# A change to a kernel

A Trainium2 kernel in raw Bass. Each change is traced through the code before it is run; then its result is given, and at the end why.

## The inputs

From the reference program:

~~~python
D_MODEL = 1024
BATCH = 1
SEQ = 512
DEPTH = 2
CHUNK = 64
D_MIX = D_MODEL
HEAD_DIM = 64
N_Q_HEADS = 8
N_KV_HEADS = 2
GQA_GROUP = N_Q_HEADS // N_KV_HEADS
D_ATTN = N_Q_HEADS * HEAD_DIM
D_KV = N_KV_HEADS * HEAD_DIM
WINDOW = 128
WINDOW_CHUNKS = WINDOW // CHUNK
ROPE_THETA = 10000.0
D_LRU = D_MIX - D_ATTN
LRU_BLOCKS = 8
LRU_BLOCK_DIM = D_LRU // LRU_BLOCKS
LRU_CONV_WIDTH = 4
LRU_C = 8.0
D_IN_PROJ = D_ATTN + 2 * D_KV + 2 * D_LRU
D_FF = 3 * D_MODEL
FFN_CONV_WIDTH = 3
N_MOD = 6
NORM_EPS = 1e-6
MASK_VALUE = -1e30
kernel_name = "hybrid_swa_sink_rglru_convffn_sandwich_adaln"
~~~

The reference program's inputs, by name, type and shape:

~~~text
x: float32 [1, 512, 1024]
c: float32 [1, 1024]
positions: int32 [1, 512]
ada_w: float32 [2, 1024, 6144]
ada_b: float32 [2, 6144]
mix_pre_g: float32 [2, 1024]
mix_post_g: float32 [2, 1024]
w_in: float32 [2, 1024, 1792]
attn_sinks: float32 [2, 8]
lru_conv_w: float32 [2, 4, 512]
lru_conv_b: float32 [2, 512]
lru_w_a: float32 [2, 8, 64, 64]
lru_b_a: float32 [2, 512]
lru_w_x: float32 [2, 8, 64, 64]
lru_b_x: float32 [2, 512]
lru_lambda: float32 [2, 512]
grp_g_attn: float32 [2, 512]
grp_g_lru: float32 [2, 512]
w_out: float32 [2, 1024, 1024]
ffn_pre_g: float32 [2, 1024]
ffn_post_g: float32 [2, 1024]
ffn_w_up: float32 [2, 1024, 6144]
ffn_conv_w: float32 [2, 3, 6144]
ffn_conv_b: float32 [2, 6144]
ffn_w_down: float32 [2, 3072, 1024]
~~~

## The kernel

This version passes the check below. Parts that the changes do not touch are left out, as marked.

~~~python
import numpy as np
import concourse.bass as bass
from concourse import mybir
from contextlib import ExitStack
P = 128
DEPTH, SEQ, D = 2, 512, 1024
CHUNK, HD, NQ, NKV = 64, 64, 8, 2
D_ATTN, D_LRU = 512, 512
DFF = 3072
EPS = 1e-6
MASK = -1e30
THETA = 10000.0
KT = D // P
AT, LT = D_ATTN // P, D_LRU // P
QT = SEQ // P
PAIRS = DFF // P
GROUPS = PAIRS // KT
PROJ = ["k"] + ["q"] * AT + ["v"] + ["x"] * LT + ["g"] * LT
NPROJ = len(PROJ)
NOUT = KT
GSTEP = 3 * KT
NCH = NPROJ + NOUT + GROUPS * GSTEP
# ... lines 23 to 57 left out
GRP = 6
SLOTS_W = 6
PE_SHIFT = (0, 2, 4, 6)
SLAB = GRP * P
HALF = SEQ // 2
BACK = 2
def build(nc, A):
# ... lines 65 to 67 left out
    with ctx:
# ... lines 69 to 81 left out
        mH = sb("mH", [P, KT, SEQ], fp32r)
        mL = sb("mL", [P, KT, SEQ], fp32r)
# ... lines 84 to 90 left out
        hH = sb("hH", [P, KT, SEQ], fp32r)
        hL = sb("hL", [P, KT, SEQ], fp32r)
# ... lines 93 to 102 left out
        ones = sb("ones", [P, P])
# ... lines 104 to 122 left out
        def bank(b, n=1):
            return ps[:, b * SEQ:(b + n) * SEQ]
# ... lines 125 to 139 left out
        xsq = [Rf[:, 0:4 * HALF], Rf[:, 4 * HALF:8 * HALF]]
# ... lines 141 to 146 left out
        RING = [n for n in range(DEPTH * NCH) if n not in SIDE]
        def ring_next(n, ahead):
            at_ = RING.index(n) + ahead
            return RING[at_] if at_ < len(RING) else None
# ... lines 151 to 170 left out
        def block_pair(n, kt):
            if n < GRP:
                at_ = slice(kt * SLAB + n * P, kt * SLAB + (n + 1) * P)
# ... lines 174 to 199 left out
        w_in = [sem(f"w_in{i}") for i in range(SLOTS_W)]
# ... lines 201 to 222 left out
        x_half, xsq_ready, x_summed = sem("x_half"), sem("xsq_ready"), sem("x_summed")
        x_cols, x_sd, x_rs, x_rb = sem("x_cols"), sem("x_sd"), sem("x_rs"), sem("x_rb")
# ... lines 225 to 249 left out
        def pair_done(l, stage, h, i):
            if h == 0:
                return half_done, halves_before(l, stage) + i + 1
            first = [0, NPROJ, FFN0, NCH - GRP][stage]
# ... lines 254 to 258 left out
        STAT_BANK = [0, 4]
        POST_BANK = [1, 7]
        X_BANK = [6, 7]
        def norm_half(l, k, h):
            return 2 * (2 * l + k) + h + 1
# ... lines 264 to 282 left out
        FIRST_X = PROJ.index("x")
        FIRST_G = NPROJ - LT
# ... lines 285 to 294 left out
        for _g in range(GROUPS):
            for _p in range(GRP // 2 if _g == 0 else 0, KT):
                _n = 2 if _g == 0 and _p < GRP else 1
# ... lines 298 to 302 left out
        assert _u == DEPTH * NMOD * KT, _u
        UNIT0 = 2 * KT - len(PE_SHIFT)
        IN_UNITS = range(2 * KT, 3 * KT)
        LATE_UNITS = range(3 * KT, DEPTH * NMOD * KT)
        def unit_slot(u):
            return u % 2 if u in IN_UNITS else 2 + u % 3
# ... lines 309 to 313 left out
        def _(sp):
# ... lines 315 to 329 left out
            def refill(n):
                if n is None:
                    return
                if n < 2 * GRP:
                    sp.wait_ge(*[(group_kt, 2), (group_kt, 3), (group_kt, 4), (group_kt, 6),
                                 (chunk_done, GRP), (chunk_done, GRP)][slot(n)])
                else:
                    sp.wait_ge(chunk_done, ring_next(n, -SLOTS_W) + 1)
# ... lines 338 to 344 left out
            for n in range(GRP, GRP + 4):
                refill(n)
            sp.wait_ge(ada_used, 9)
            ada_fill(IN_UNITS[0])
            ada_fill(IN_UNITS[1])
            for n in range(GRP + 4, 2 * GRP):
                refill(n)
            for l in range(DEPTH):
                for i in range(NCH):
                    if l == 0 and i < GRP:
                        continue
                    if l * NCH + i not in SIDE:
                        refill(ring_next(l * NCH + i, SLOTS_W))
                    if i in (NPROJ - 1, NCH - KT - 1):
                        first = l * NCH + (NPROJ + NOUT if i == NPROJ - 1 else NCH) - 2
                        sp.wait_ge(chunk_done, l * NCH + i + 1)
                        load(first)
                        load(first + 1)
# ... lines 363 to 372 stand in the diff
                            unit_refill(u, u - 2)
                        sp.wait_ge(o_mm, QT)
                        for u in LATE_UNITS[:3]:
                            ada_fill(u)
# ... lines 377 to 382 left out
            for h in range(2):
                for q in range(2):
                    sp.wait_ge(x_half, 2 * (norm_half(DEPTH - 1, 1, h) - 1) + q + 1)
# ... lines 386 to 389 left out
        def _(pool):
# ... lines 391 to 397 left out
            const(ones[:, :], 1.0)
# ... lines 399 to 406 left out
            def link(ins):
                W.mark(ins)
                pool.wait_ge(pool_self, W.n)
            pool.wait_ge(sin_ready, 2)
            link(GTS(sinT[:, :], sinT[:, :], sign, 0.0, ALU.mult, ALU.add))
            link(GTT(cosT[:, :], cosT[:, :], cosT[:, :], ALU.mult))
# ... lines 413 to 416 left out
            link(GTT(s2, s2, s1, ALU.mult))
            link(GTT(s1, s2, s2, ALU.mult))
            link(GTS(s3, s1, 1.0 / 17, 1.0 / 15, ALU.mult, ALU.add))
            for k in range(13, 0, -2):
                link(GTT(s3, s3, s1, ALU.mult))
                link(GTS(s3, s3, 1.0 / k, 1.0, ALU.add, ALU.mult))
            link(GTT(s3, s3, s2, ALU.mult))
            link(GTS(s1, lam, -0.5, 0.0, ALU.mult, ALU.max))
            link(GTT(s3, s3, s1, ALU.add))
            link(GTS(spl[:, :, :], s3, 8.0, 0.0, ALU.mult, ALU.add))
# ... lines 427 to 429 left out
        def _(act):
# ... lines 431 to 433 left out
            def split_step(n):
                if n is None or n >= DEPTH * NCH:
                    return
                act.wait_ge(*landed(n))
                nc.scalar.activation(high_of(n), raw_of(n), ACT.Copy).then_inc(w_hi, 1)
# ... lines 439 to 448 left out
            def post_root(l, k, h):
                at_ = slice(2 * h, 2 * h + 2)
                if k == 0:
                    act.wait_ge(var_ready, 2 * l + h + 1)
                    nc.scalar.activation(sdp[:, at_], var4[:, at_], ACT.Sqrt).then_inc(post_sd, 1)
                else:
                    act.wait_ge(post_cols, norm_half(l, k, h))
                    nc.scalar.activation(sdp[:, at_], bank(STAT_BANK[h])[:, 0:2], ACT.Sqrt, bias=eps,
                                         scale=1.0 / D).then_inc(post_sd, 1)
            def x_squares(l, k, h, q):
                act.wait_ge(x_half, 2 * (norm_half(l, k, h) - 1) + q + 1)
                nc.scalar.activation(xsq[q].rearrange("p (j t) -> p j t", j=4), x4[:, 4 * q:4 * q + 4, part_of(h)],
                                     ACT.Square).then_inc(xsq_ready, 1)
            def x_root(l, k, h):
                act.wait_ge(x_cols, norm_half(l, k, h))
# ... lines 464 to 473 left out
            nc.scalar.activation(nil[:, :], ones[:, :], ACT.Copy, scale=0.0).then_inc(nil_ready, 1)
# ... lines 475 to 502 left out
            def in_swaps(l, h, i):
# ... lines 504 to 510 left out
                if i == 2:
                    if h == 0:
                        act.wait_ge(v_pad, l + 1)
                    nc.scalar.activation(vT[:, CHUNK + h * HALF:CHUNK + (h + 1) * HALF],
                                         pair_bank(h, i)[:, HALF:2 * HALF], ACT.Copy).then_inc(v_copied, 1)
# ... lines 516 to 520 left out
            for l in range(DEPTH):
                B = l * NCH
                par_l = par[:, l, :]
                def x_bias(j):
                    act.wait_ge(chunk_done, B + FIRST_X + j + 1)
                    nc.scalar.activation(xc[:, j, :], bank(in_bank(FIRST_X + j)), ACT.Identity, bias=pcol(l, "lcb", j),
                                         scale=pcol(l, "lcw", (CONVW - 1) * LT + j)).then_inc(x_base, 1)
                def gate_out(j):
                    act.wait_ge(chunk_done, B + FIRST_G + j + 1)
                    act.wait_ge(gated_ready, l * LT + j + 1)
                    if j < LT - 1:
                        nc.scalar.activation(xc[:, j, :], bank(in_bank(FIRST_G + j)), ACT.Copy).then_inc(g_copied, 1)
# ... lines 533 to 582 left out
                def lru_high(j):
                    act.wait_ge(lru_tmp, lru_no(l, j))
                    nc.scalar.activation(mH[:, AT + j, :], yt(AT + j), ACT.Copy).then_inc(lru_hi, 1)
# ... lines 586 to 733 left out
                U0 = B + FFN0
# ... lines 735 to 740 left out
                split_step(U0)
                x_squares(l, 0, 0, 1)
                split_step(U0 + 1)
                out_evict(1, 2)
                split_step(U0 + 2)
                split_step(U0 + 3)
# ... lines 747 to 755 left out
                split_step(U0 + 4)
                hi_half(l, 0, 0, 6)
                hi_half(l, 0, 0, 7)
                split_step(U0 + 5)
# ... lines 760 to 779 left out
                if l + 1 < DEPTH:
                    act.dma_start(gw[:, :, :], A["gw"][l + 1]).then_inc(gw_in, 16)
                for p in range(3):
                    pair_base(1, p)
                    for c in range(2 * p, 2 * p + 2):
                        if c:
                            split_step(ring_next(U0 + c, SLOTS_W - 1))
                    pair_gelu(1, p)
                    pair_high(1, p)
                for g in range(GROUPS):
                    for c in range(GRP if g == 0 else 0, 2 * KT):
# ... lines 791 to 797 left out
                                                 ACT.Gelu_apprx_tanh).then_inc(f_gelu, 1)
                        act.wait_ge(chunk_done, n + 1)
                        col = g * KT + p + (c % 2) * PAIRS
                        nc.scalar.activation(
# ... lines 802 to 811 stand in the diff
                        split_step(ring_next(B + down_no(g, j), SLOTS_W - 1))
                fetch_sqrt()
                D0 = B + down_no(GROUPS - 1, 0)
                N0 = B + NCH
                act.wait_ge(dn_read, dn_no(l, GROUPS - 1, 0))
                nc.scalar.activation(sum_full, yt(0), ACT.Square)
                split_step(D0 + 5)
                act.wait_ge(dn_read, dn_no(l, GROUPS - 1, 1))
                square(l, 1, 0, yt(1))
                split_step(D0 + 6)
                split_step(D0 + 7)
# ... lines 823 to 832 left out
                split_step(N0)
                down_squares(0, 0)
                split_step(N0 + 1)
# ... lines 836 to 838 left out
                if l == DEPTH - 1:
# ... lines 840 to 844 left out
                split_step(N0 + 2)
                x_squares(l, 1, 0, 0)
                split_step(N0 + 3)
# ... lines 848 to 858 left out
                split_step(N0 + 4)
                hi_half(l, 1, 0, 6)
                hi_half(l, 1, 0, 7)
                split_step(N0 + 5)
# ... lines 863 to 876 left out
                split_step(N0 + 6)
                split_step(N0 + 7)
                in_swaps(l + 1, 1, 2)
        @block.vector
        def _(dve):
            V = Tally(dve_self)
            TT, TS, STT = nc.vector.tensor_tensor, nc.vector.tensor_scalar, nc.vector.scalar_tensor_tensor
            def self_wait():
                dve.wait_ge(dve_self, V.n)
            def link(ins):
                V.mark(ins)
                self_wait()
            def lo_chunk(n):
                if n is None or n >= DEPTH * NCH:
                    return
                dve.wait_ge(w_hi, w_no(n))
                TT(low_of(n), raw_of(n), high_of(n).bitcast(fp32), ALU.subtract).then_inc(w_lo, 1)
# ... lines 894 to 903 left out
            def mod_unit(u):
                seg, kt = divmod(u, KT)
                dve.wait_ge(ada_in[unit_slot(u)], unit_fill(u) * 16)
                dot_unit(ada_slots[unit_slot(u)], seg, kt)
                if kt == KT - 1:
                    dve.wait_ge(ada_used, used)
                    link(TT(mod[:, seg, :], mod[:, seg, :], bias_col(seg), ALU.add))
            def factors(l, which):
# ... lines 912 to 914 left out
                if which % 2 == 0:
                    link(STT(out=fac[:, l, which, :], in0=m, scalar=1.0, in1=g, op0=ALU.add, op1=ALU.mult))
                else:
                    link(TT(fac[:, l, which, :], m, g, ALU.mult))
            def add_square(l, k, s, h):
                dve.wait_ge(sq_ready, add_no(l, k, s))
                TT(sum_of[h], sum_of[h], sqb[add_no(l, k, s) % 2], ALU.add).then_inc(sq_used, 1)
                dve.wait_ge(sq_used, add_no(l, k, s))
            def post_variance(l, h):
                dve.wait_ge(post_cols, norm_half(l, 0, h))
                at_ = slice(2 * h, 2 * h + 2)
                STT(out=var4[:, at_], in0=bank(STAT_BANK[h])[:, 0:2], scalar=1.0 / D, in1=eps_a[:, at_],
                    op0=ALU.mult, op1=ALU.add).then_inc(var_ready, 1)
            def post_recip(l, k, h):
                dve.wait_ge(post_sd, norm_half(l, k, h))
                at_ = slice(2 * h, 2 * h + 2)
                nc.vector.reciprocal(rsp[:, at_], sdp[:, at_]).then_inc(post_rs, 1)
            def x_update(l, k, h, q):
                dve.wait_ge(post_rb, norm_half(l, k, h))
                if k == 0:
                    dve.wait_ge(out_copied, l * KT + 4 * h + 4)
                for j in range(4 * q, 4 * q + 4):
                    V.mark(STT(out=yt(j)[:, part_of(h)], in0=yt(j)[:, part_of(h)], scalar=fac[:, l, 2 * k + 1, j:j + 1],
                               in1=bank(POST_BANK[h])[:, 0:HALF], op0=ALU.mult, op1=ALU.mult))
# ... lines 939 to 948 stand in the diff
                nc.vector.reciprocal(rsx[:, at_], sdx[:, at_]).then_inc(x_rs, 1)
            def tmp_half(l, k, h, j):
                gains = fac[:, l, 2, :] if k == 0 else fac[:, l + 1, 0, :]
                dve.wait_ge(x_rb, norm_half(l, k, h))
                dve.wait_ge(x_half, 2 * (norm_half(l, k, h) - 1) + j // 4 + 1)
                STT(out=yt(j)[:, part_of(h)], in0=xt(j)[:, part_of(h)], scalar=gains[:, j:j + 1],
                    in1=bank(X_BANK[h])[:, 0:HALF], op0=ALU.mult, op1=ALU.mult).then_inc(tmp_ready, 1)
            def lo_half(l, k, h, j):
                bias = mod[:, l * NMOD + 3, :] if k == 0 else mod[:, (l + 1) * NMOD, :]
                dve.wait_ge(hi_ready, h_ready(l, k, h, j))
                STT(out=hL[:, j, part_of(h)], in0=yt(j)[:, part_of(h)], scalar=bias[:, j:j + 1],
                    in1=hi_of(hL)[:, j, part_of(h)], op0=ALU.add, op1=ALU.subtract).then_inc(lo_ready, 1)
            def hi_of(dst):
                return (hH if dst is hL else mH)[:, :, :].bitcast(fp32)
            dve.wait_ge(early_in, 48)
            dve.wait_ge(c_exp, 1)
            link(TS(ctmp, ctmp, 1.0, None, ALU.add))
            link(nc.vector.reciprocal(ctmp, ctmp))
            TT(csil, craw, ctmp, ALU.mult).then_inc(csil_ready, 1)
            ang, turns = R[:, 0, :], R[:, 1, :]
            link(nc.vector.tensor_copy(R[:, 2, :], sq[:, :].bitcast(i32)))
            link(TS(ang, R[:, 2, :], freq, None, ALU.mult))
            for unit in (COARSE, 1.0):
                link(TS(turns, ang, 1.0 / (TWO_PI * unit), ROUND_MAGIC, ALU.mult, ALU.add))
                link(TS(turns, turns, ROUND_MAGIC, None, ALU.subtract))
                for piece in PI_PARTS:
                    link(STT(out=ang, in0=turns, scalar=-piece * unit, in1=ang, op0=ALU.mult, op1=ALU.add))
            PI = 3.1415925
            TS(ang, ang, PI, -PI, ALU.min, ALU.max).then_inc(ang_ready, 1)
            for h in range(1, 4):
                dve.wait_ge(presq_ready, h + 1)
                TT(scr[:, :], scr[:, :], presq[h], ALU.add).then_inc(presq_used, 1)
                dve.wait_ge(presq_used, h)
            TT(ssq, scr[:, 0:SEQ], scr[:, SEQ:2 * SEQ], ALU.add).then_inc(ssq_ready, 1)
            dve.wait_ge(params_in, 16)
            gain_pre = par[:, 0, COLS["mix_pre"]:COLS["mix_pre"] + KT]
            link(STT(out=gain1, in0=bias_col(1), scalar=1.0, in1=gain_pre, op0=ALU.add, op1=ALU.mult))
# ... lines 986 to 988 left out
            for kt in range(KT):
# ... lines 990 to 1002 left out
                TT(mod[:, 0, kt:kt + 1], sums, bias_col(0, kt, 1), ALU.add).then_inc(shift_ready, 1)
# ... lines 1004 to 1009 left out
                TT(slab_of(wL, kt), slab_of(raw, kt), slab_of(wH, kt).bitcast(fp32), ALU.subtract).then_inc(slab_lo, 1)
                dve.wait_ge(shift_ready, kt + 1)
                dve.wait_ge(hi_ready, kt + 1)
                STT(out=hL[:, kt, :], in0=rt(kt), scalar=mod[:, 0, kt:kt + 1], in1=hi_of(hL)[:, kt, :],
# ... lines 1014 to 1018 left out
            def rope(l, h, i):
# ... lines 1020 to 1029 left out
                if i == 0:
                    TT(kd[:, CHUNK + h * HALF:CHUNK + (h + 1) * HALF], t1[:, 0:HALF], t2[:, 0:HALF], ALU.add)
                    TT(yt(0)[:, part_of(h)], t1[:, HALF:], t2[:, HALF:], ALU.add).then_inc(rope_done, 1)
                else:
                    first = 2 * i - 1
                    TT(y4[:, first:first + wide, part_of(h)], both(t1), both(t2), ALU.add).then_inc(rope_done, 1)
            for l in range(DEPTH):
                B = l * NCH
# ... lines 1038 to 1062 left out
                def normalise(t):
# ... lines 1064 to 1070 left out
                    TT(sc, sc, bc(d8), ALU.mult).then_inc(p_ready, 1)
# ... lines 1072 to 1076 left out
                def taps(j):
                    acc = bank(in_bank(FIRST_X + j))
                    dve.wait_ge(x_base, l * LT + j + 1)
                    for k in range(CONVW - 2, -1, -1):
# ... lines 1081 to 1084 left out
                        if k:
                            link(ins)
                    ins.then_inc(taps_done, 1)
                def drives(j):
                    dve.wait_ge(aT_ready, l * LT + j + 1)
                    link(STT(out=R[:, j, :], in0=Adec[:, j, :], scalar=1.0, in1=R[:, j, :],
                             op0=ALU.add, op1=ALU.mult))
                    link(TS(Adec[:, j, :], R[:, j, :], -1.0, 1.0, ALU.mult, ALU.add))
                    STT(out=R[:, j, :], in0=Adec[:, j, :], scalar=1.0, in1=R[:, j, :],
                        op0=ALU.add, op1=ALU.mult).then_inc(b2_ready, 1)
                def gated(j):
                    dve.wait_ge(sig_done, l * LT + j + 1)
                    TT(I[:, j, :], I[:, j, :], xc[:, j, :], ALU.mult).then_inc(gated_ready, 1)
                def drive(j):
                    dve.wait_ge(root_ready, l + 1)
                    dve.wait_ge(gated_ready, l * LT + j + 1)
                    TT(I[:, j, :], I[:, j, :], R[:, j, :], ALU.mult).then_inc(drive_ready, 1)
# ... lines 1102 to 1105 left out
                def product(j):
# ... lines 1107 to 1111 left out
                    TT(yt(AT + j), yt(AT + j), xc[:, j, :], ALU.mult).then_inc(l_ready, 1)
                def lru_sum(j):
                    dve.wait_ge(lsq_ready, l * LT + j + 1)
                    link(TT(I[:, 0, :], I[:, 0, :], I[:, j, :], ALU.add))
                def attn_low(t):
                    dve.wait_ge(attn_hi, l * QT + t + 1)
                    at_ = slice(t * P, (t + 1) * P)
                    for j in range(AT):
                        last = STT(out=mL[:, j, at_], in0=bank(O_BANK)[:, j * P:(j + 1) * P], scalar=pcol(l, "g_attn", j),
                                   in1=mH[:, j, at_].bitcast(fp32), op0=ALU.mult, op1=ALU.subtract)
                    last.then_inc(attn_lo, 1)
                O0 = B + NPROJ
                if l == 0:
                    dve.wait_ge(rope_ready, 1)
                    nc.vector.memset(vT[:, 0:CHUNK], 0.0).then_inc(v_pad, 1)
                    mod_unit(IN_UNITS[0])
# ... lines 1128 to 1133 left out
                    rope(0, 1, 0)
                    softmax(0)
                    taps(0)
                    lo_chunk(B + 10)
                    rope(0, 1, 1)
# ... lines 1139 to 1144 stand in the diff
                    gated(0)
                    taps(2)
                    lo_chunk(B + 13)
                    taps(3)
                    lo_chunk(O0)
                    drives(0)
                    normalise(1)
                    softmax(2)
                    lo_chunk(O0 + 1)
                    attn_low(0)
                    out_squares(0)
# ... lines 1156 to 1162 stand in the diff
                    attn_low(1)
                    drives(1)
                    gated(3)
                    drives(2)
                    mod_unit(IN_UNITS[3])
# ... lines 1168 to 1173 left out
                    mod_unit(IN_UNITS[4])
                    lo_chunk(O0 + 4)
                    drive(0)
                    mod_unit(IN_UNITS[5])
                    drive(1)
                    lo_chunk(O0 + 5)
                    mod_unit(IN_UNITS[6])
                    drive(2)
                    mod_unit(IN_UNITS[7])
# ... lines 1183 to 1258 left out
                TT(ratio, sd8[:, 0:QT], rs8[:, QT:2 * QT], ALU.mult).then_inc(rs_ready, 1)
# ... lines 1260 to 1265 left out
                def lru_low(j):
                    dve.wait_ge(lru_hi, lru_no(l, j))
                    TT(mL[:, AT + j, :], yt(AT + j), mH[:, AT + j, :].bitcast(fp32), ALU.subtract).then_inc(lru_lo, 1)
# ... lines 1269 to 1279 left out
                def pair_taps(h, p):
                    dve.wait_ge(p_base, l * 6 + 3 * h + p + 1)
                    at_ = h * HALF
                    for back in (1, BACK):
                        for c in (2 * p, 2 * p + 1):
                            col = p + (c % 2) * PAIRS
                            w = pcol(l, "fcw", (2 - back) * 2 * PAIRS + col)
                            buf, acc = R[:, c % 4, :], pair_bank(h, p)[:, (c % 2) * HALF:(c % 2 + 1) * HALF]
                            if h:
                                V.mark(STT(out=buf[:, at_:at_ + back], in0=edge[:, c, BACK - back:BACK], scalar=w,
                                           in1=buf[:, at_:at_ + back], op0=ALU.mult, op1=ALU.add))
                            ins = STT(out=buf[:, at_ + back:at_ + HALF], in0=acc[:, 0:HALF - back], scalar=w,
                                      in1=buf[:, at_ + back:at_ + HALF], op0=ALU.mult, op1=ALU.add)
                            if back == 1:
                                V.mark(ins)
                        if back == 1:
                            if h == 0:
                                accs = pair_bank(h, p).rearrange("p (c t) -> p c t", c=2)
                                nc.vector.tensor_copy(edge[:, 2 * p:2 * p + 2, :], accs[:, :, HALF - BACK:HALF])
                            self_wait()
                    ins.then_inc(p_taps, 1)
                def pair_product(h, p):
                    dve.wait_ge(p_gelu, l * 6 + 3 * h + p + 1)
                    dve.wait_ge(p_taps, l * 6 + 3 * h + p + 1)
                    TT(I[:, 2 + p % 2, part_of(h)], I[:, p % 2, part_of(h)], R[:, (2 * p + 1) % 4, part_of(h)],
                       ALU.mult).then_inc(p_mul, 1)
                def pair_low(h, p):
# ... lines 1307 to 1310 left out
                    ins = TT(mL[:, p, part_of(h)], I[:, 2 + p % 2, part_of(h)], mH[:, p, part_of(h)].bitcast(fp32),
# ... lines 1312 to 1314 left out
                U0 = B + FFN0
                factors(l, 1)
                late(6, 3)
                add_square(l, 0, 0, 0)
                late(9, 3)
                add_square(l, 0, 1, 0)
                late(12, 1)
                add_square(l, 0, 2, 0)
                dve.sem_inc(post_summed, 1)
                late(13, 1)
                post_variance(l, 0)
# ... lines 1326 to 1339 stand in the diff
                add_square(l, 0, 4, 1)
                lo_half(l, 0, 0, 0)
                tmp_half(l, 0, 0, 2)
                tmp_half(l, 0, 0, 3)
                lo_half(l, 0, 0, 1)
                add_square(l, 0, 5, 1)
# ... lines 1346 to 1352 left out
                post_recip(l, 0, 1)
                tmp_half(l, 0, 0, 6)
                tmp_half(l, 0, 0, 7)
                lo_half(l, 0, 0, 5)
# ... lines 1357 to 1366 stand in the diff
                lo_half(l, 0, 1, 0)
                tmp_half(l, 0, 1, 2)
                lo_half(l, 0, 1, 1)
                tmp_half(l, 0, 1, 3)
# ... lines 1371 to 1389 left out
                for p in range(3):
                    pair_taps(1, p)
                    for c in range(2 * p, 2 * p + 2):
                        if c:
                            lo_chunk(ring_next(U0 + c, SLOTS_W - 1))
                    pair_product(1, p)
                    pair_low(1, p)
                for g in range(GROUPS):
                    for c in range(GRP if g == 0 else 0, 2 * KT):
# ... lines 1399 to 1404 left out
                        link(STT(out=buf[:, 1:], in0=acc[:, 0:SEQ - 1],
                                 scalar=pcol(l, "fcw", 2 * PAIRS + col),
                                 in1=buf[:, 1:], op0=ALU.mult, op1=ALU.add))
                        STT(out=buf[:, 2:], in0=acc[:, 0:SEQ - 2],
                            scalar=pcol(l, "fcw", col),
                            in1=buf[:, 2:], op0=ALU.mult, op1=ALU.add).then_inc(f_taps, 1)
                        if c % 2:
# ... lines 1412 to 1422 stand in the diff
                    for j in range(KT):
                        n = B + down_no(g, j)
                        dve.wait_ge(chunk_done, n + 1)
                        acc = bank(4 + j % 2)
                        if g == 0:
                            nc.vector.tensor_copy(yt(j), acc).then_inc(dn_read, 1)
                        else:
                            TT(yt(j), acc, yt(j), ALU.add).then_inc(dn_read, 1)
                        lo_chunk(ring_next(n, SLOTS_W - 1))
                        units(down_no(g, j))
                D0 = B + down_no(GROUPS - 1, 0)
                N0 = B + NCH
                last_l = l == DEPTH - 1
                def down_full(j):
                    dve.wait_ge(chunk_done, D0 + j + 1)
                    TT(yt(j), bank(4 + j % 2), yt(j), ALU.add).then_inc(dn_read, 1)
                def down_half(h, i):
                    dve.wait_ge(*pair_done(l, DOWN_, h, i))
                    ys = y4[:, 2 + 2 * i:4 + 2 * i, part_of(h)]
                    TT(ys, pair_bank(h, i).rearrange("p (j t) -> p j t", j=2), ys, ALU.add).then_inc(dn_half, 1)
                def fold_full(h):
                    link(TT(sum_of[h][:, 0:HALF], sum_of[h][:, 0:HALF], sum_full[:, part_of(h)], ALU.add))
                    dve.sem_inc(post_summed, 1)
                down_full(0)
                lo_chunk(D0 + 5)
                down_full(1)
                lo_chunk(D0 + 6)
                lo_chunk(D0 + 7)
                factors(l, 3)
                dve.wait_ge(sq_ready, add_no(l, 1, 0))
                TT(sum_full, sum_full, sqb[add_no(l, 1, 0) % 2], ALU.add).then_inc(sq_used, 1)
                dve.wait_ge(sq_used, add_no(l, 1, 0))
                lo_chunk(N0)
                down_half(0, 0)
                lo_chunk(N0 + 1)
                down_half(0, 1)
                add_square(l, 1, 1, 0)
                down_half(0, 2)
                add_square(l, 1, 2, 0)
                fold_full(0)
                if last_l:
                    post_recip(l, 1, 0)
                    down_half(1, 0)
                    x_update(l, 1, 0, 0)
                    down_half(1, 1)
                    x_update(l, 1, 0, 1)
                    add_square(l, 1, 3, 1)
                    down_half(1, 2)
                    add_square(l, 1, 4, 1)
                    fold_full(1)
                    post_recip(l, 1, 1)
                    x_update(l, 1, 1, 0)
                    x_update(l, 1, 1, 1)
                    continue
                factors(l + 1, 0)
                down_half(1, 0)
# ... lines 1479 to 1490 stand in the diff
                down_half(1, 2)
                tmp_half(l, 1, 0, 2)
                tmp_half(l, 1, 0, 3)
                lo_half(l, 1, 0, 1)
                add_square(l, 1, 4, 1)
# ... lines 1496 to 1501 left out
                post_recip(l, 1, 1)
                tmp_half(l, 1, 0, 6)
                tmp_half(l, 1, 0, 7)
                lo_half(l, 1, 0, 5)
# ... lines 1506 to 1515 stand in the diff
                tmp_half(l, 1, 1, 1)
                lo_half(l, 1, 1, 0)
                tmp_half(l, 1, 1, 2)
                lo_half(l, 1, 1, 1)
# ... lines 1520 to 1535 left out
                lo_chunk(N0 + 6)
                lo_chunk(N0 + 7)
                rope(l + 1, 1, 2)
        @block.tensor
        def _(pe):
            def mm(out, a, b, start, stop, **kw):
                return nc.tensor.matmul(out, a, b, start=start, stop=stop, **kw)
            def tile_products(acc, n, hi_, lo_, ready=None, midway=None):
                pe.wait_ge(w_lo, w_no(n))
                for kt in range(KT):
# ... lines 1546 to 1548 left out
                    if ready:
                        hi_sem, hi_value, lo_sem, lo_value = ready(kt)
                        pe.wait_ge(hi_sem, hi_value)
                        mm(acc, a, hi_[:, kt, :], kt == 0, False)
                        mm(acc, al, hi_[:, kt, :], False, False)
                        pe.wait_ge(lo_sem, lo_value)
                        last = mm(acc, a, lo_[:, kt, :], False, kt == KT - 1)
                        continue
                    mm(acc, a, hi_[:, kt, :], kt == 0, False)
                    mm(acc, a, lo_[:, kt, :], False, False)
                    last = mm(acc, al, hi_[:, kt, :], False, kt == KT - 1)
                last.then_inc(chunk_done, 1)
            def open_bank(h, i):
                mm(pair_bank(h, i), nil[:, :], nil[:, 0:1].broadcast_to([P, SEQ]), True, False)
            def half_products(acc, n, h, hi_, lo_, kts, opens, closes, ready=None):
                for kt in kts:
                    a, al = block_pair(n, kt)
                    first = opens and kt == kts[0]
                    final = closes and kt == KT - 1
                    if ready:
                        hi_sem, hi_value, lo_sem, lo_value = ready(kt)
                        pe.wait_ge(hi_sem, hi_value)
                        mm(acc, a, hi_[:, kt, part_of(h)], first, False)
                        mm(acc, al, hi_[:, kt, part_of(h)], False, False)
                        pe.wait_ge(lo_sem, lo_value)
                        last = mm(acc, a, lo_[:, kt, part_of(h)], False, final)
                        continue
                    mm(acc, a, hi_[:, kt, part_of(h)], first, False)
                    mm(acc, a, lo_[:, kt, part_of(h)], False, False)
                    last = mm(acc, al, hi_[:, kt, part_of(h)], False, final)
                return last
            def pair_acc(h, i, c):
                return pair_bank(h, i)[:, (c % 2) * HALF:(c % 2 + 1) * HALF]
# ... lines 1582 to 1586 left out
            def first_group():
                for h in range(2):
                    for i in range(GRP // 2):
                        open_bank(h, i)
                for kt in range(KT - 2):
                    pe.wait_ge(slab_lo, kt + 1)
                    pe.wait_ge(hi_ready, kt + 1)
                    for c in range(GRP):
                        a, al = block_pair(c, kt)
                        for h in range(2):
                            mm(pair_acc(h, c // 2, c), a, hH[:, kt, part_of(h)], False, False)
                            mm(pair_acc(h, c // 2, c), al, hH[:, kt, part_of(h)], False, False)
# ... lines 1599 to 1601 left out
                    for c in range(GRP):
                        a, al = block_pair(c, kt)
                        for h in range(2):
                            last = mm(pair_acc(h, c // 2, c), a, hL[:, kt, part_of(h)], False, False)
                    last.then_inc(group_kt, 1)
                for h in range(2):
                    for c in range(GRP):
                        for kt in range(KT - 2, KT):
# ... lines 1610 to 1613 left out
                            last = half_products(pair_acc(h, c // 2, c), c, h, hH, hL, [kt], False, c % 2 == 1)
                        finish(last, h, c)
            def next_group(n0, l, k, between):
                ready = lambda h: lambda kt: (hi_ready, h_ready(l, k, h, kt), lo_ready, h_ready(l, k, h, kt))
                for h in range(2):
                    open_bank(h, 0)
                    open_bank(h, 1)
                    for kt in range(KT - 2):
                        pe.wait_ge(hi_ready, h_ready(l, k, h, kt))
                        for c in range(4):
                            if h == 0 and kt == 0:
                                pe.wait_ge(w_lo, w_no(n0 + c))
                            a, al = block_pair(n0 + c, kt)
                            mm(pair_acc(h, c // 2, c), a, hH[:, kt, part_of(h)], False, False)
                            mm(pair_acc(h, c // 2, c), al, hH[:, kt, part_of(h)], False, False)
                        pe.wait_ge(lo_ready, h_ready(l, k, h, kt))
                        for c in range(4):
                            a, al = block_pair(n0 + c, kt)
                            mm(pair_acc(h, c // 2, c), a, hL[:, kt, part_of(h)], False, False)
                        between(h, kt)
                    for c in range(4):
                        last = half_products(pair_acc(h, c // 2, c), n0 + c, h, hH, hL, [KT - 2, KT - 1], False,
                                             c % 2 == 1, ready(h) if c == 0 else None)
                        finish(last, h, c)
# ... lines 1638 to 1644 stand in the diff
                out = bank(6) if lru is not None else bank(7)
                def cols(g, src):
                    for t in range(QT):
                        last = mm(out[:, g * QT + t:g * QT + t + 1], src[:, t * P:(t + 1) * P], ones[:, 0:1], True, True)
                    return last
# ... lines 1650 to 1654 left out
            def half_sums(h, at_, src):
                for t in range(2):
                    for g in range(2):
                        first = g * HALF + t * P
                        last = mm(bank(STAT_BANK[h])[:, at_ + t:at_ + t + 1], src[:, first:first + P], ones[:, 0:1],
                                  g == 0, g == 1)
                return last
            def half_spread(b, h, rs):
                for t in range(2):
                    last = mm(bank(b)[:, t * P:(t + 1) * P], rs[:, 2 * h + t:2 * h + t + 1].broadcast_to([P, P]),
                              ident[:, :], True, True)
                return last
            def post_sums_mm(l, k, h):
                pe.wait_ge(post_summed, norm_half(l, k, h))
                half_sums(h, 0, sum_of[h]).then_inc(post_cols, 1)
            def post_spread(l, k, h):
# ... lines 1671 to 1678 stand in the diff
            def norm_spread(m, b, rs=rs8):
                pe.wait_ge(rs_ready, m + 1)
                for t in range(QT):
                    last = mm(bank(b)[:, t * P:(t + 1) * P], rs[:, t:t + 1].broadcast_to([P, P]), ident[:, :], True, True)
                last.then_inc(rb_ready, 1)
            def shift_sums(kt):
                pe.wait_ge(stage_in[2 * kt + 1], 16)
                for k in range(KT):
                    last = mm(bank(7)[:, 8 + kt:9 + kt], stage[:, 2 * kt + 1, k * P:(k + 1) * P], csil[:, k:k + 1],
# ... lines 1688 to 1692 left out
            for kt in range(KT):
                last = mm(bank(4, 2)[:, kt * P:(kt + 1) * P], csil[:, kt:kt + 1].broadcast_to([P, P]), ident[:, :],
# ... lines 1695 to 1700 left out
            for l in range(DEPTH):
                B = l * NCH
                def gates(j):
# ... lines 1704 to 1710 left out
                    mm(bank(ba), gw[:, j, :], xc[:, j, :], True, True)
                    mm(bank(bx), gw[:, LT + j, :], xc[:, j, :], True, True).then_inc(gate_mm, 1)
                def values(h):
                    pe.wait_ge(v_copied, 2 * l + h + 1)
                    pe.wait_ge(rope_done, rope_no(l, h, 2) if h == 0 else rope_no(l, h, 0))
                    for w in range(4):
                        first = (4 * h + w) * CHUNK
                        last = nc.tensor.transpose(bank(VALUE_BANK[h])[:, w * P:(w + 1) * P],
                                                   vT[:, first:first + P], ident[:, :])
                    last.then_inc(vw_mm, 1)
                def scores_mm(t):
# ... lines 1722 to 1724 left out
                    for s in range(NQ):
                        at_ = HD * (s // AT)
                        for half in range(2):
                            w = (2 * t + half) * CHUNK
                            last = mm(bank(0, 2)[half * CHUNK:(half + 1) * CHUNK, s * P:(s + 1) * P],
                                      yt(s % AT)[at_:at_ + HD, w:w + CHUNK],
                                      kd[at_:at_ + HD, w:w + P], True, True)
                    last.then_inc(s_mm, 1)
                def probs_transposed(t):
                    pe.wait_ge(p_ready, l * QT + t + 1)
                    if t == 0:
                        pe.wait_ge(rope_done, (l + 1) * GRP)
# ... lines 1737 to 1782 left out
                def behind(i):
# ... lines 1784 to 1787 left out
                    if i == FIRST_X + 1 and l == 0:
                        scores_mm(1)
                    if i == FIRST_X + 1 and l == 1:
                        gates(0)
                    if i == FIRST_X + 2 and l == 0:
                        gates(0)
                    if i == FIRST_X + 2 and l == 1:
                        probs_transposed(0)
                    if i == FIRST_X + 3 and l == 0:
                        gates(1)
                    if i == FIRST_X + 3 and l == 1:
# ... lines 1799 to 1801 left out
                    if i == FIRST_G and l == 0:
                        scores_mm(2)
                    if i == FIRST_G and l == 1:
                        probs_transposed(1)
                    if i == FIRST_G + 1 and l == 0:
                        outputs_mm(1)
                        gates(3)
                    if i == FIRST_G + 2 and l == 0:
                        outputs_mm(2)
                    if i == FIRST_G + 3 and l == 1:
# ... lines 1812 to 1816 left out
                for i in range(GRP, NPROJ):
                    if i >= GRP + 2:
                        if i - 2 < FIRST_G:
                            pe.wait_ge(taps_done, l * LT + i - 2 - FIRST_X + 1)
                        else:
                            pe.wait_ge(g_copied, l * LT + i - 2 - FIRST_G + 1)
                    tile_products(bank(in_bank(i)), B + i, hH, hL, midway=lambda: midway(i))
                    behind(i)
                O0, U0 = B + NPROJ, B + FFN0
# ... lines 1826 to 1828 left out
                for h in range(2):
                    pe.wait_ge(attn_hi, l * QT + 2 * h + 2)
                    pe.wait_ge(attn_lo, l * QT + 2 * h + 2)
                    for c in range(GRP):
# ... lines 1833 to 1836 left out
                        half_products(pair_acc(h, c // 2, c), O0 + c, h, mH, mL, range(AT), False, False)
# ... lines 1838 to 1847 left out
                for h in range(2):
                    for c in range(GRP):
                        last = half_products(pair_acc(h, c // 2, c), O0 + c, h, mH, mL, range(AT, KT), False,
                                             c % 2 == 1, lru_ready if h == 0 and c == 0 else None)
# ... lines 1852 to 1858 stand in the diff
                            pe.wait_ge(w_lo, w_no(O0 + c))
                        last = half_products(pair_acc(h, c // 2, c), O0 + c, h, mH, mL, range(KT), True, True)
                        finish(last, h, c)
                x_sums_mm(l, 0, 0)
                x_spread(l, 0, 0)
                def statistics(k):
                    def between(h, at_):
                        if h:
                            return
                        if at_ == 1:
                            post_sums_mm(l, k, 1)
                        if at_ == 3:
# ... lines 1871 to 1877 stand in the diff
                for g in range(GROUPS):
                    for c in range(GRP if g == 0 else 0, 2 * KT):
                        u = g * 2 * KT + c
                        if u in (8, 9, 10, 11):
# ... lines 1882 to 1884 left out
                        tile_products(bank(up_bank(u)), B + up_no(g, c), hH, hL)
                    for j in range(KT if g < GROUPS - 1 else 2):
# ... lines 1887 to 1892 left out
                        tile_products(bank(4 + j % 2), B + down_no(g, j), mH, mL, ready)
                D0 = B + down_no(GROUPS - 1, 0)
                for h in range(2):
                    for c in range(2, KT):
                        i = c // 2 - 1
                        if h == 0:
                            pe.wait_ge(w_lo, w_no(D0 + c))
                            if c == 2:
# ... lines 1901 to 1916 stand in the diff
                    post_sums_mm(l, 1, 1)
                    post_spread(l, 1, 1)
def columns(a):
    a = np.asarray(a)
    return np.swapaxes(a.reshape(*a.shape[:-1], a.shape[-1] // P, P), -1, -2)
def kernel(**inputs):
# ... lines 1923 to 1925 left out
    L = DEPTH
# ... lines 1927 to 1953 left out
    slabs = np.ascontiguousarray(stream[:GRP].reshape(GRP, P, KT, P).transpose(2, 1, 0, 3)).reshape(KT, P, SLAB)
# ... lines 1955 to 1996 left out
~~~

## The check

Each version is built for the chip and then run in the instruction-level simulator with its race detector on. The run must end, and the outputs must be finite and agree with the reference within bounds. A version can fail by a data race, a semaphore race, a deadlock, NaN or inf, wrong values, a read of memory that it has not written, or a refusal by the build. The simulator fills memory that was never written with NaN and refuses most reads of bytes that still belong to an earlier tile.

## Change 1, to the kernel above

~~~diff
--- before.py
+++ after.py
@@ -363,10 +363,11 @@
                     if l == 0 and i in UNITS and not NPROJ <= i < FFN0:
                         for u in UNITS[i]:
                             unit_refill(unit_after(u), u)
-                    if l == 0 and i == FIRST_G:
+                    if l == 0 and i == FIRST_X:
                         unit_refill(IN_UNITS[2], IN_UNITS[0])
-                    if l == 0 and i == FIRST_G + 2:
+                    if l == 0 and i == FIRST_X + 3:
                         unit_refill(IN_UNITS[3], IN_UNITS[1])
+                    if l == 0 and i == FIRST_G + 1:
                         unit_refill(IN_UNITS[4], IN_UNITS[2])
                     if l == 0 and i == NPROJ - 1:
                         for u in IN_UNITS[5:]:
@@ -802,10 +803,10 @@
                             R[:, c % 4, :], bank(up_bank(u)), ACT.Identity,
                             bias=par_l[:, COLS["fcb"] + col:COLS["fcb"] + col + 1],
                             scale=pcol(l, "fcw", 2 * 2 * PAIRS + col)).then_inc(f_base, 1)
-                        split_step(ring_next(n, SLOTS_W - 1))
                         if c % 2:
                             act.wait_ge(f_mul, f_no(l, u) // 2)
                             nc.scalar.activation(mH[:, p, :], I[:, 2 + p % 2, :], ACT.Copy).then_inc(act_hi, 1)
+                        split_step(ring_next(n, SLOTS_W - 1))
                     if g == GROUPS - 1:
                         break
                     for j in range(KT):
@@ -939,10 +940,9 @@
                 self_wait()
                 xs, ys = x4[:, 4 * q:4 * q + 4, part_of(h)], y4[:, 4 * q:4 * q + 4, part_of(h)]
                 TT(xs, xs, ys, ALU.add).then_inc(x_half, 1)
-            def x_sums(l, k, h):
-                dve.wait_ge(xsq_ready, 2 * norm_half(l, k, h))
-                link(TT(xsq[0], xsq[0], xsq[1], ALU.add))
-                TT(xsq[0][:, 0:2 * HALF], xsq[0][:, 0:2 * HALF], xsq[0][:, 2 * HALF:], ALU.add).then_inc(x_summed, 1)
+            def x_fold(l, k, h, q):
+                dve.wait_ge(xsq_ready, 2 * (norm_half(l, k, h) - 1) + q + 1)
+                TT(xsq[q][:, 0:2 * HALF], xsq[q][:, 0:2 * HALF], xsq[q][:, 2 * HALF:], ALU.add).then_inc(x_summed, 1)
             def x_recip(l, k, h):
                 dve.wait_ge(x_sd, norm_half(l, k, h))
                 at_ = slice(2 * h, 2 * h + 2)
@@ -1139,6 +1139,7 @@
                     lo_chunk(B + 11)
                     rope(0, 1, 2)
                     lo_chunk(B + 12)
+                    mod_unit(IN_UNITS[1])
                     taps(1)
                     normalise(0)
                     softmax(1)
@@ -1156,7 +1157,6 @@
                     gated(1)
                     normalise(2)
                     softmax(3)
-                    mod_unit(IN_UNITS[1])
                     gated(2)
                     out_squares(1)
                     mod_unit(IN_UNITS[2])
@@ -1326,14 +1326,18 @@
                 post_recip(l, 0, 0)
                 x_update(l, 0, 0, 0)
                 x_update(l, 0, 0, 1)
-                add_square(l, 0, 3, 1)
+                x_fold(l, 0, 0, 0)
                 lo_chunk(U0)
-                x_sums(l, 0, 0)
+                x_fold(l, 0, 0, 1)
                 late(14, 2)
                 factors(l, 2)
-                lo_chunk(U0 + 1)
+                add_square(l, 0, 3, 1)
+                if l:
+                    lo_chunk(U0 + 1)
+                x_recip(l, 0, 0)
+                if l == 0:
+                    lo_chunk(U0 + 1)
                 lo_chunk(U0 + 2)
-                x_recip(l, 0, 0)
                 lo_chunk(U0 + 3)
                 tmp_half(l, 0, 0, 0)
                 tmp_half(l, 0, 0, 1)
@@ -1357,10 +1361,11 @@
                 lo_half(l, 0, 0, 6)
                 x_update(l, 0, 1, 0)
                 lo_half(l, 0, 0, 7)
+                lo_chunk(U0 + 4)
                 x_update(l, 0, 1, 1)
-                lo_chunk(U0 + 4)
+                x_fold(l, 0, 1, 0)
+                x_fold(l, 0, 1, 1)
                 lo_chunk(U0 + 5)
-                x_sums(l, 0, 1)
                 x_recip(l, 0, 1)
                 tmp_half(l, 0, 1, 0)
                 tmp_half(l, 0, 1, 1)
@@ -1412,11 +1417,10 @@
                             dve.wait_ge(f_gelu, f_no(l, u) // 2)
                             dve.wait_ge(f_taps, f_no(l, u))
                             TT(I[:, 2 + p % 2, :], I[:, p % 2, :], buf, ALU.mult).then_inc(f_mul, 1)
-                        lo_chunk(ring_next(n, SLOTS_W - 1))
-                        if c % 2:
                             dve.wait_ge(act_hi, pr + 1)
                             TT(mL[:, p, :], I[:, 2 + p % 2, :], mH[:, p, :].bitcast(fp32),
                                ALU.subtract).then_inc(act_lo, 1)
+                        lo_chunk(ring_next(n, SLOTS_W - 1))
                         units(up_no(g, c))
                     if g == GROUPS - 1:
                         break
@@ -1479,12 +1483,13 @@
                 post_recip(l, 1, 0)
                 x_update(l, 1, 0, 0)
                 x_update(l, 1, 0, 1)
+                x_fold(l, 1, 0, 0)
+                down_half(1, 1)
+                x_fold(l, 1, 0, 1)
                 lo_chunk(N0 + 2)
-                down_half(1, 1)
-                x_sums(l, 1, 0)
-                lo_chunk(N0 + 3)
                 add_square(l, 1, 3, 1)
                 x_recip(l, 1, 0)
+                lo_chunk(N0 + 3)
                 tmp_half(l, 1, 0, 0)
                 tmp_half(l, 1, 0, 1)
                 lo_half(l, 1, 0, 0)
@@ -1506,10 +1511,11 @@
                 lo_half(l, 1, 0, 6)
                 x_update(l, 1, 1, 0)
                 lo_half(l, 1, 0, 7)
+                lo_chunk(N0 + 4)
                 x_update(l, 1, 1, 1)
-                lo_chunk(N0 + 4)
+                x_fold(l, 1, 1, 0)
+                x_fold(l, 1, 1, 1)
                 lo_chunk(N0 + 5)
-                x_sums(l, 1, 1)
                 x_recip(l, 1, 1)
                 nc.vector.memset(vT[:, 0:CHUNK], 0.0).then_inc(v_pad, 1)
                 tmp_half(l, 1, 1, 0)
@@ -1638,7 +1644,9 @@
                     for c in range(4, GRP):
                         if h == 0:
                             pe.wait_ge(w_lo, w_no(n0 + c))
-                        last = half_products(pair_acc(h, c // 2, c), n0 + c, h, hH, hL, range(KT), True, True)
+                        half_products(pair_acc(h, c // 2, c), n0 + c, h, hH, hL, range(KT // 2), True, False)
+                        between(h, KT + GRP + c)
+                        last = half_products(pair_acc(h, c // 2, c), n0 + c, h, hH, hL, range(KT // 2, KT), False, True)
                         finish(last, h, c)
                         between(h, KT + c)
             def norm_cols(m, lru=None):
@@ -1671,8 +1679,13 @@
                 pe.wait_ge(post_rs, norm_half(l, k, h))
                 half_spread(POST_BANK[h], h, rsp).then_inc(post_rb, 1)
             def x_sums_mm(l, k, h):
-                pe.wait_ge(x_summed, norm_half(l, k, h))
-                half_sums(h, 2, xsq[0]).then_inc(x_cols, 1)
+                pe.wait_ge(x_summed, 2 * norm_half(l, k, h))
+                for t in range(2):
+                    for g in range(4):
+                        first = g % 2 * HALF + t * P
+                        last = mm(bank(STAT_BANK[h])[:, 2 + t:3 + t], xsq[g // 2][:, first:first + P], ones[:, 0:1],
+                                  g == 0, g == 3)
+                last.then_inc(x_cols, 1)
             def x_spread(l, k, h):
                 pe.wait_ge(x_rs, norm_half(l, k, h))
                 half_spread(X_BANK[h], h, rsx).then_inc(x_rb, 1)
@@ -1852,7 +1865,7 @@
                         finish(last, h, c)
                         if h == 1 and c == 1:
                             post_sums_mm(l, 0, 0)
-                        if h == 1 and c == 3:
+                        if h == 1 and c == 2:
                             post_spread(l, 0, 0)
                     for c in range(GRP, NOUT):
                         if h == 0:
@@ -1871,7 +1884,7 @@
                             post_spread(l, k, 1)
                         if at_ == KT + 4:
                             x_sums_mm(l, k, 1)
-                        if at_ == KT + 5:
+                        if at_ == KT + GRP + 5:
                             x_spread(l, k, 1)
                     return between
                 next_group(U0, l, 0, statistics(0))
@@ -1901,16 +1914,17 @@
                                 pe.wait_ge(f_taps, f_no(l, 2 * PAIRS - 1))
                         elif c == 4:
                             pe.wait_ge(dn_read, dn_no(l, GROUPS - 1, 1))
-                        last = half_products(pair_acc(h, i, c), D0 + c, h, mH, mL, range(KT), True, True)
+                        half_products(pair_acc(h, i, c), D0 + c, h, mH, mL, range(KT // 2), True, False)
+                        if h == 1 and c == 3:
+                            post_spread(l, 1, 0)
+                        if h == 1 and c == 7 and l + 1 < DEPTH:
+                            x_spread(l, 1, 0)
+                        last = half_products(pair_acc(h, i, c), D0 + c, h, mH, mL, range(KT // 2, KT), False, True)
                         finish(last, h, c)
                         if h == 1 and c == 2:
                             post_sums_mm(l, 1, 0)
-                        if h == 1 and c == 3:
-                            post_spread(l, 1, 0)
                         if h == 1 and c == 6 and l + 1 < DEPTH:
                             x_sums_mm(l, 1, 0)
-                        if h == 1 and c == 7 and l + 1 < DEPTH:
-                            x_spread(l, 1, 0)
                 if l + 1 < DEPTH:
                     next_group(B + NCH, l, 1, statistics(1))
                 else:
~~~

### Trace

1. The hunks in order.
- SP: the triggers for IN_UNITS[2], [3] and [4] move to FIRST_X, FIRST_X+3 and FIRST_G+1 (`ada_slots`, `ada_used`).
- ACT and DVE FFN loop: `split_step` and `lo_chunk` move behind the `act_hi` and `act_lo` work.
- `x_sums` becomes `x_fold` per q, so `x_summed` rises twice per half. It touches `xsq[0]` and `xsq[1]`.
- `mod_unit(IN_UNITS[1])` moves up, before `taps(1)`.
- DVE, k=0: folds, `add_square(l,0,3,1)`, `x_recip` and `lo_chunk` are reordered in both halves.
- DVE, k=1: the same, with `down_half(1, 1)` between the folds.
- PE `next_group`: chunks 4 and 5 are split at kt 4, with `between(h, KT+GRP+c)` in the middle.
- PE `x_sums_mm`: four matmuls per column over both xsq buffers.
- PE out projection: `post_spread(l,0,0)` moves from c==3 to c==2.
- PE `statistics`: `x_spread` moves to index 19.
- PE down projection: h=1 `post_spread(l,1,0)` moves into the middle of c==3, and `x_spread(l,1,0)` into the middle of c==7.

2. Counts of `x_summed`. Half number norm_half(0,0,0)=1 gets two increments, and PE waits for 2. Number 2 waits for 4, and norm_half(0,1,0)=3 waits for 6. For (0,0,0), `x_fold` waits for `xsq_ready` 1 then 2. `x_squares` increments once per q. The counts agree.

3. Does `x_fold` need a link between its two halves? Fold q=0 touches only `xsq[0]` and fold q=1 only `xsq[1]`. Each reads columns 512:1024 and 0:512 and writes 0:512 in place at the same element positions. Nothing on DVE reads the result, and PE reads it only after `x_summed` reaches its full value.

4. Can ACT overwrite `xsq` for h=1 while PE reads h=0? `x_squares(l,k,1,0)` needs the `x_half` of h=1, issued on DVE after `x_recip(l,k,0)`. That waits for `x_sd`, which follows ACT's `act.wait_ge(x_cols, ...)`. `last.then_inc(x_cols, 1)` sits on the last of the eight matmuls, and the Trainium skill's TensorE page says matmuls complete in program order. Ordered.

5. Accumulation flags in `x_sums_mm`: for t=0, g=0 starts and g=3 stops, then t=1 starts. The PSUM page says a start clears the bits of the bank, not its data. Column 2 is already finished when column 3 starts, so its sum survives. The sources are `xsq[0]` at t*128 and 256+t*128, then the same in `xsq[1]`. Together they cover the folded four blocks of 256 columns.

6. `next_group`, h=0. The new between indices are 14+4=18 and 14+5=19; the old ones are 0..5, 12 and 13. Only 19 triggers `x_spread(l,k,1)`, after index 12 has run `x_sums_mm`. For this, DVE must reach `x_recip(l,0,1)`. It passes `x_fold` twice and `lo_chunk(U0+5)`, none of which asks for chunk 5 to finish. The bank written is 7; the definition of `pair_bank` is left out, so its disjointness from pair (0,2) is not shown.

7. DVE `lo_chunk(U0 + 4)` now precedes `x_update(l,0,1,1)`. ACT issues `split_step(U0 + 4)` before `hi_half(l,0,0,7)`, and DVE has already waited for that through `lo_half(l,0,0,7)`. No new wait results.

8. FFN loop: `act_hi` is produced by ACT after `f_mul`. ACT no longer does `split_step` first, and DVE no longer needs it before `act_hi`. Both engines moved the same way, so no crossing wait appears.

9. Down projection, layer 0, where each wait on `post_rs` needs a producer. PE at h=1, c=2 finishes, then issues `post_sums_mm(l,1,0)`. At h=1, c=3 it issues kt 0..3 without closing, then `post_spread(l,1,0)`. That begins with `pe.wait_ge(post_rs, norm_half(l, k, h))`, where norm_half(0,1,0)=2*(0+1)+0+1=3.

10. Who brings `post_rs` to 3? Only `post_recip` increments it: (0,0,0) gives 1, (0,0,1) gives 2, (0,1,0) gives 3. The DVE order for a layer that is not the last is `fold_full(0)`, `factors(l + 1, 0)`, `down_half(1, 0)`, then `post_recip(l, 1, 0)`. The hunk at 1479 opens with `post_recip(l, 1, 0)`, directly behind the printed `down_half(1, 0)`.

11. What does `down_half(1, 0)` wait for? `dve.wait_ge(*pair_done(l, DOWN_, h, i))` with h=1, i=0. The last lines of `pair_done` are left out, but its base for this stage is NCH-GRP, which is D0+2. The pair is c=2 and c=3, since i = c//2 - 1 = 0 for both. The following TT reads all of `pair_bank(1, 0)`, both the c=2 and c=3 halves of 256 columns, so its wait has to cover the finish of c=3.

12. Can the finish of c=3 happen first? In the new code `finish(last, h, c)` for c=3 comes after the second `half_products`, which comes after `post_spread` in PE's program order. PE stands at `post_rs >= 3`. DVE stands in `down_half(1,0)`, waiting for the completion of c=3. `post_recip` is behind that wait on the same DVE queue. Before the change `post_spread` came after `finish` of c=3, so the cycle did not exist. Could a weaker `pair_done`, satisfied by c=2 alone, break it? Then the TT would read columns that PE is still accumulating, which the old version would also have done.

13. The last layer differs: `post_recip(l, 1, 0)` stands before `down_half(1, 0)`, so the same PE placement is live there. Layer 0 is reached first, though, and takes the other branch.

14. Remaining places. Mid c=7 `x_spread(l,1,0)` needs `x_recip`, preceded by `down_half(1, 1)` (c=4,5) and `add_square(l,1,3,1)`, both possible before c=7 closes. Out projection: `post_spread(l,0,0)` after c=2 needs `post_recip(l,0,0)`, and the printed DVE lines ahead of it wait for no out pair of h=1; ACT's order there is left out. The SP refill moves depend on `unit_refill` waits that are left out; `mod_unit(IN_UNITS[1])` moves earlier, as its slot's refill does.

15. Weighing: the counts, flags and buffer reuse of the new fold close. The finding is the cycle in layer 0's down projection: PE waits inside chunk 3 for `post_rs` 3, and DVE waits for chunk 3 before producing it. It holds on every schedule, and no race of equal certainty comes before it. The forecast is a run that never ends.

Verdict before the run: it deadlocks (chance of passing: 4 in 100).

### Result

The version deadlocked.

~~~text
DeadlockException: Deadlock detected!
simulate(): machine quiescent with 57 timeline(s) still parked — deadlock:
  core 0 I-11605: parked on SemWait { wait: SyncWait { sync_type: semaphore, id: 96, ant_name: Some("barrier_Pool_Activation_PE_DVE_SP_gather"), wait_mode: sem_ge_imm, wait_value: Some(4), wait_reg: None }, receive_overhead_ns: 8 }
  core 0 I-1441: parked on SemWait { wait: SyncWait { sync_type: semaphore, id: 235, ant_name: Some("dn_half"), wait_mode: sem_ge_imm, wait_value: Some(4), wait_reg: None }, receive_overhead_ns: 8 }
  core 0 I-3514: parked on SemWait { wait: SyncWait { sync_type: semaphore, id: 121, ant_name: Some("chunk_done"), wait_mode: sem_ge_imm, wait_value: Some(90), wait_reg: None }, receive_overhead_ns: 7 }
[cut]
~~~

## Why change 1 failed

Another version passed the same check. Against the failing version:

~~~diff
--- before.py
+++ after.py
@@ -1479,8 +1479,8 @@
                     x_update(l, 1, 1, 1)
                     continue
                 factors(l + 1, 0)
+                post_recip(l, 1, 0)
                 down_half(1, 0)
-                post_recip(l, 1, 0)
                 x_update(l, 1, 0, 0)
                 x_update(l, 1, 0, 1)
                 x_fold(l, 1, 0, 0)
~~~

The hang is a cycle between PE and DVE in layer 0's last down projection. At h=1, c=3, PE issues the first four kt of that chunk and then `post_spread(l, 1, 0)`, which waits `post_rs` for `norm_half(0,1,0)` = 3. The rest of the chunk and its `finish(last, h, c)` stand behind that wait. The third increment comes from DVE's `post_recip(l, 1, 0)`, which stands behind `down_half(1, 0)`.

That call waits for the pair c=2, 3. NCH is 94 and D0 is 86, so the pair is chunks 88 and 89, complete at `chunk_done` 90. I-3514 is parked on that value and is likely the DVE wait. `dn_half` 4 is the increment that `down_half(1, 0)` would give after three from h=0, so I-1441 likely waits behind it. The message names no engine for either.

The passing kernel had the same DVE order but issued `post_spread` after c=3 had finished. The repair puts `post_recip(l, 1, 0)` before `down_half(1, 0)`, the order the last layer already had. `post_rs` then no longer needs chunk 89. This cures the cycle.

The rule comes from the code: each engine runs its own stream, and a wait that only a later instruction can satisfy never passes. The Trainium skill's page on hangs lists unsatisfiable semaphore waits as a cause, so a chip would hang too (not run).

The trace in hindsight. The forecast was right. Steps 9 to 12 decided it: `post_rs` 3 is needed inside chunk c=3, while DVE produces it only after waiting for that chunk. Recounted, `norm_half(0,1,0)` is 3 and D0+2 is 88, which puts the pair's completion at the printed 90. Step 11 inferred the awaited value because the last lines of `pair_done` are left out; the printed `chunk_done` 90 fits that inference. Step 14 left ACT's order and the `unit_refill` waits open, and step 6 left the disjointness of bank 7 open. The failing run does not settle these. The other version keeps those lines and passed the check, so they block nothing there.

To carry over. When a wait on one engine moves from after a chunk's completion into the middle of it, follow the awaited semaphore to its producer and check that nothing ahead of it on that queue waits for the same chunk. Do this for each branch separately, since here the last layer had the safe order and layer 0 did not.
